# A change to a kernel

A Trainium2 kernel in raw Bass. Each change is traced through the code before it is run; then its result is given, and at the end why.

## The inputs

From the reference program:

~~~python
D_MODEL = 1024
BATCH = 1
SEQ = 1024
DEPTH = 1
SSM_GROUP = 16
SSM_STATE = 64
SSM_WIDTH = D_MODEL // 2
SSM_GROUPS = SSM_WIDTH // SSM_GROUP
HEAD_DIM = 64
ATTN_PATTERNS = ((128, 1), (512, 4), (2048, 16))
N_PATTERNS = len(ATTN_PATTERNS)
HEADS_PER_PATTERN = (D_MODEL // 2) // HEAD_DIM
N_ATTN_HEADS = N_PATTERNS * HEADS_PER_PATTERN
ATTN_WIDTH = N_ATTN_HEADS * HEAD_DIM
ATTN_OUT = HEADS_PER_PATTERN * HEAD_DIM
BLOCK = 128
N_IN = SSM_WIDTH + 3 * ATTN_WIDTH + 2 * D_MODEL
D_FF = 2816
CONV_WIDTH = 3
EPS = 1e-6
kernel_name = "hybrid_s5_dilated_attn_convffn"
_drawn_inputs = setup_inputs
def setup_inputs(seed: int = 0) -> dict:
    key = jax.random.key(seed)
    ks = jax.random.split(key, 24)
    f32 = jnp.float32
    def nrm(k, shape, scale):
        return jax.random.normal(k, shape, f32) * scale
    gp = (DEPTH, SSM_GROUPS, SSM_STATE)
    return {
        'x': nrm(ks[0], (BATCH, SEQ, D_MODEL), 1.0),
        'norm_mix_g': 1.0 + nrm(ks[1], (DEPTH, D_MODEL), 0.02),
        'w_in': nrm(ks[2], (DEPTH, D_MODEL, N_IN), D_MODEL ** -0.5),
        'ssm_lambda_re': -0.5 * jnp.exp(nrm(ks[3], gp, 0.05)),
        'ssm_lambda_im': jnp.broadcast_to(jnp.pi * jnp.arange(SSM_STATE, dtype=f32), gp) + nrm(ks[4], gp, 0.01),
        'ssm_log_dt': jax.random.uniform(ks[5], (DEPTH, SSM_GROUPS), f32, math.log(1e-3), math.log(1e-1)),
        'ssm_b_re': nrm(ks[6], (DEPTH, SSM_GROUPS, SSM_STATE, SSM_GROUP), (2 * SSM_GROUP) ** -0.5),
        'ssm_b_im': nrm(ks[7], (DEPTH, SSM_GROUPS, SSM_STATE, SSM_GROUP), (2 * SSM_GROUP) ** -0.5),
        'ssm_c_re': nrm(ks[8], (DEPTH, SSM_GROUPS, SSM_GROUP, SSM_STATE), SSM_STATE ** -0.5),
        'ssm_c_im': nrm(ks[9], (DEPTH, SSM_GROUPS, SSM_GROUP, SSM_STATE), SSM_STATE ** -0.5),
        'ssm_d': nrm(ks[10], (DEPTH, SSM_WIDTH), 1.0),
        'glu_w_val': nrm(ks[11], (DEPTH, SSM_WIDTH, D_MODEL), SSM_WIDTH ** -0.5),
        'glu_w_gate': nrm(ks[12], (DEPTH, SSM_WIDTH, D_MODEL), SSM_WIDTH ** -0.5),
        'q_norm_g': 1.0 + nrm(ks[13], (DEPTH, HEAD_DIM), 0.02),
        'k_norm_g': 1.0 + nrm(ks[14], (DEPTH, HEAD_DIM), 0.02),
        'w_attn_up': nrm(ks[15], (DEPTH, ATTN_OUT, D_MODEL), ATTN_OUT ** -0.5),
        'w_out': nrm(ks[16], (DEPTH, D_MODEL, D_MODEL), D_MODEL ** -0.5),
        'norm_ffn_g': 1.0 + nrm(ks[17], (DEPTH, D_MODEL), 0.02),
        'ffn_w_gate': nrm(ks[18], (DEPTH, D_MODEL, D_FF), D_MODEL ** -0.5),
        'ffn_w_up': nrm(ks[19], (DEPTH, D_MODEL, D_FF), D_MODEL ** -0.5),
        'ffn_conv_w': nrm(ks[20], (DEPTH, CONV_WIDTH, D_FF), CONV_WIDTH ** -0.5),
        'ffn_conv_b': nrm(ks[21], (DEPTH, D_FF), 0.01),
        'ffn_w_down': nrm(ks[22], (DEPTH, D_FF, D_MODEL), D_FF ** -0.5),
    }
def setup_inputs(seed=0):
    import zlib
    import numpy as np
    out = dict(_drawn_inputs(seed))
    spreads = {}
    factors = {'norm_mix_g': 6.747,
     'ssm_lambda_re': 8.0,
     'ssm_lambda_im': 2.804,
     'ssm_log_dt': 2.904,
     'ssm_b_re': 3.929,
     'ssm_b_im': 3.977,
     'ssm_c_re': 3.93,
     'ssm_c_im': 4.009,
     'q_norm_g': 8.0,
     'k_norm_g': 8.0,
     'norm_ffn_g': 3.701,
     'ffn_conv_b': 8.0}
    for name, (base, spread) in spreads.items():
        noise = np.random.default_rng([zlib.crc32(name.encode()), seed]).standard_normal(out[name].shape)
        drawn = base * np.exp(spread * noise) if base else spread * noise
        out[name] = __import__('jax').numpy.asarray(drawn.astype(out[name].dtype))
    for name, factor in factors.items():
        out[name] = (out[name] * factor).astype(out[name].dtype)
    return out
~~~

## The kernel

This version passes the check below. Parts that the changes do not touch are left out, as marked.

~~~python
from contextlib import ExitStack
import numpy as np
import concourse.bass as bass
from concourse import mybir
F32 = mybir.dt.float32
F32R = mybir.dt.float32r
ALU = mybir.AluOpType
ACT = mybir.ActivationFunctionType
P = 128
T = 1024
D = 1024
KC = D // P
HT = 512
# ... lines 14 to 29 left out
NF = FF // P
# ... lines 31 to 44 left out
NK = NF // 2
STEPS = 7 * NK
# ... lines 47 to 54 left out
        self.eng, self.sem, self.base, self.n = eng, sem, 0, 0
    def link(self, ins):
        self.n += 1
        ins.then_inc(self.sem, 1)
        self.eng.wait_ge(self.sem, self.base + self.n)
# ... lines 60 to 65 left out
def bass_hybrid_block(nc, xT, wblocks, wup, masks, consts, gmix, gffn, gqk, lam, bmat, cmat, dsk, cw, smallc, out):
    ctx = ExitStack()
    with ctx:
        def sem(name):
            return ctx.enter_context(nc.semaphore(name))
# ... lines 71 to 78 left out
        wsum_scr = nc.dram_tensor("wsum_scr", [2, NK, P, T], F32).ap()
# ... lines 80 to 84 left out
        ident, blk_ones, ones = cst_s[:, 0], cst_s[:, 1], cst_s[:, 2]
# ... lines 86 to 98 left out
        with ExitStack() as s:
            sb = tensors(s)
            a12 = sb("a12", [P, 4, HT])
# ... lines 102 to 133 left out
        with ExitStack() as s:
            sb = tensors(s)
            qkv_t = [[sb(f"{x}{g}", [P, T]) for x in ("qn", "kn", "vv")] for g in range(2)]
            sp = sb("sp", [P, 4, 2, 256])
            ptr = sb("ptr", [P, 2, HT])
# ... lines 139 to 192 left out
        with ExitStack() as s:
# ... lines 194 to 200 left out
            ws = [sb("ws0", [P, 2, T])]
            sg2 = sb("sg2", [P, 2, HT])
            t2 = sb("t2", [P, 2, HT])
            ws.append(sb("ws1", [P, 2, T]))
# ... lines 205 to 250 left out
        bank = [ctx.enter_context(nc.psum_tensor(f"bank{i}", [P, HT], F32)) for i in range(8)]
        b_proj, b_nb, b_s, b_t, b_o = bank[0:2], bank[2], bank[3:5], bank[5], bank[6:8]
# ... lines 253 to 262 left out
        sql_done, ones_done = sem("sql_done"), sem("ones_done")
        pev, sq_done, ss_done, rn_done, nrm_done = (sem(x) for x in ("pev", "sq_done", "ss_done", "rn_done", "nrm_done"))
        vt_done, vev_done = sem("vt_done"), sem("vev_done")
        s_done, smx_done, exp_done, t_done, tev, pv_done = (sem(x) for x in ("s_done", "smx_done", "exp_done", "t_done", "tev", "pv_done"))
        mask_in = [sem(f"mask_in{g}") for g in range(NPAT)]
        st_copied, st_out, new_in, wgt_in, wgt_exp, wgt_done, wgt_out = (
            sem(x) for x in ("st_copied", "st_out", "new_in", "wgt_in", "wgt_exp", "wgt_done", "wgt_out"))
        o_raw = sem("o_raw")
        mt_done, d_read, ab_in, merged = (sem(x) for x in ("mt_done", "d_read", "ab_in", "merged"))
        pool_dma, u_out = sem("pool_dma"), sem("u_out")
        o_in, osplit = [sem(f"o_in{i}") for i in range(HP - 1)], sem("osplit")
        sg_done, zb_done = sem("sg_done"), sem("zb_done")
        zb_out = [sem(f"zb_out{i}") for i in range(2)]
        bc_in, tb_done, gt_done, gp_done = sem("bc_in"), sem("tb_done"), sem("gt_done"), sem("gp_done")
        tr_done, w1_done, kt_done, m_in = (sem(x) for x in ("tr_done", "w1_done", "kt_done", "m_in"))
        u_in, rt_in, v_done, state_done, y_done, y_ev, y_out = (
            sem(x) for x in ("u_in", "rt_in", "v_done", "state_done", "y_done", "y_ev", "y_out"))
        mm_zero = sem("mm_zero")
        y_in, ydu, yg_done, ysplit_hi, ysplit = [sem(f"y_in{i}") for i in range(HP)], sem("ydu"), sem("yg_done"), sem("ysplit_hi"), sem("ysplit")
        sga_done, sgt_done, zb_in, z_done = (sem(x) for x in ("sga_done", "sgt_done", "zb_in", "z_done"))
        zs_hi, zs_lo = sem("zs_hi"), sem("zs_lo")
        t2_done, kt_ev, ln_done = sem("t2_done"), sem("kt_ev"), sem("ln_done")
        xr_in = [sem(f"xr_in{i}") for i in range(2)]
        x1_done, x1_out = sem("x1_done"), sem("x1_out")
        hx_done, hhi_done, h_lo = sem("hx_done"), sem("hhi_done"), sem("h_lo")
        cv_done, gelu_done, ff_done = (sem(x) for x in ("cv_done", "gelu_done", "ff_done"))
        gs_done, tap_done = sem("gs_done"), sem("tap_done")
        tsc_done, tadd_done, thi_done, tlo_done = (sem(x) for x in ("tsc_done", "tadd_done", "thi_done", "tlo_done"))
        t_in = [sem(f"t_in{i}") for i in range(2)]
        pair_in = [sem(f"pair_in{i}") for i in range(2)]
        hi_p, lo_p, prod = sem("hi_p"), sem("lo_p"), sem("prod")
# ... lines 294 to 300 stand in the diff
        down_used, down_tile, down_snap, down_read = (sem(x) for x in ("down_used", "down_tile", "down_snap", "down_read"))
        acc_done = sem("acc_done")
        out_ready, out_done = sem("out_ready"), sem("out_done")
        def fbank(p, w, h):
            return bank[4 * (1 - p) + 2 * w + h][:]
        def quarter_of(k, part):
            return bt[:, 2 * (k // 4):2 * (k // 4) + 2, part, k % 4, :]
        def pbank(i):
            return bank[(i + 3) % 8][:]
        piece = {i: (qhi[:, i - 1], qlo[:, i - 1]) if i <= 3 else (phi[:, i - 4], plo[:, i - 4]) for i in range(1, SLOTS + 1)}
        def weights(u_par):
            w = pair[1 - u_par]
            return {I_A11: w[:, 0, 0:HT], I_A12: w[:, 0, HT:], "A21": w[:, 1, 0:HT], I_A22: w[:, 1, HT:],
                    I_S1: st[:, S_1], I_S2: st[:, S_2], I_S4: st[:, S_4], I_S3: st[:, S_3]}
        def conv_w(f2, p):
            return cws[:].rearrange("p (a b) c -> p b a c", b=2)[:, p, f2, :]
        def dbank(q, m):
            return bank[(3, 4, 5, 6) [m] if q % 2 == 0 else (7, 0, 1, 2)[m]][:]
        def down_weight(t):
            q, c = divmod(t, NK)
            if q in (M_1, M_2, M_4):
                rows = wblocks[116 + c + (NK if q != M_1 else 0)]
            else:
                rows = wsum_scr[0 if q in (M_6, M_7) else 1, c]
            return half(rows, 1 if q in (M_4, M_7, M_5) else 0)
        def b_part(c, k, h):
            return half(ff[:, c + NK * k, :], h)
        def down_act(t):
            q, c = divmod(t, NK)
            return b_part(c, *{M_1: (0, 0), M_2: (1, 0), M_6: (0, 0), M_7: (0, 1), M_5: (0, 1), M_4: (1, 0), M_3: (1, 1)}[q])
        def x1_part(d, m, h):
            return half((x1a, x1b)[d][:, m, :], h)
        def half(ap, h):
            return ap[:, h * HT:(h + 1) * HT]
# ... lines 335 to 338 left out
        def natural(ap, g, h):
            dil = DIL[g]
            v = ap.rearrange("p (i r) -> p r i", r=dil)
            return half(ap, h).rearrange("p (r i) -> p r i", r=1) if dil == 1 else v[:, h * dil // 2:(h + 1) * dil // 2, :]
# ... lines 343 to 351 left out
        def keys(g, s):
            return 0 if (g == 0 and s > 0) or (g == 1 and s % 2) else P
# ... lines 354 to 367 left out
        def _(sp_):
# ... lines 369 to 474 left out
                if not last:
                    sp_.wait_ge(gp_done, it + 1)
                    load_bc(it + 1)
                if not first:
                    load(b + 2, wblocks[B_E1 + 2 * it + 1], 0)
                    load(b + 3, wup[2 * it + 1], 1, HT)
                if not last:
                    load(b + 4, wblocks[B_E1 + 2 * it + 2], 0)
                    load(b + 5, wup[2 * it + 2], 1, HT)
                else:
                    load(b + 4, wblocks[48], 0)
                    load(b + 5, wblocks[49], 1)
                for p in range(2):
                    if last and p == 1:
                        sp_.wait_ge(y_done, 2 * HP)
                        for q in range(HP):
                            load_y(q)
                    sp_.wait_ge(zb_done, 4 * it + 2 * p + 4)
                    sp_.dma_start(zb_scr[2 * it + p], zb[p][:]).then_inc(zb_out[p], 16)
            def load_y(q):
                sp_.wait_ge(y_out, 16 * CH * (q + 1))
                sp_.dma_start(uraw[:, q, :], u_scr.rearrange("(q c) t -> q c t", c=P)[q]).then_inc(y_in[q], 16)
                sp_.dma_start(yraw[:, q, :], y_scr.rearrange("(q c) t -> q c t", c=P)[q]).then_inc(y_in[q], 16)
            e1(0, first=True)
            with sp_.Fori(1, 3) as it:
                e1(it)
            e1(3, last=True)
            def load_rows(c):
                if c >= 2:
                    sp_.wait_ge(ws_out[c % 2], 32 * (c // 2))
# ... lines 505 to 511 stand in the diff
            sp_.wait_ge(osplit, HP)
            for m in range(KC):
                load(B_E2 + m + 2, wblocks[50 + m], m % 2)
                if m:
                    load_rows(m - 1)
                if m > 1:
                    store_sums(m - 2)
            for p in range(2):
                sp_.wait_ge(zb_out[p], 64)
            for m in range(KC):
                sp_.wait_ge(z_done, 2 * m + 2)
                sp_.dma_start(zb2[:], zb_scr[m]).then_inc(zb_in, 16)
                load(B_VG + m + 2, wblocks[58 + m], m % 2)
                if KC - 1 + m < NK:
                    load_rows(KC - 1 + m)
                if KC - 2 + m < NK:
                    store_sums(KC - 2 + m)
            def save_x1(m):
                sp_.wait_ge(x1_done, 2 * (m + 1) + 4)
                sp_.dma_start(x1_scr[m], x1[:, m % XR, :]).then_inc(x1_out, 16)
            sp_.wait_ge(z_done, 2 * KC + 2)
            for p in range(2):
                sp_.dma_start(xin[:, p, :], xT[p]).then_inc(xr_in[p], 16)
            for m in range(2, KC):
                load(B_F + m, wblocks[64 + m], m % 2)
                save_x1(m - 2)
                sp_.dma_start(xin[:, m % 2, :], xT[m]).then_inc(xr_in[m % 2], 16)
            load(B_G, wblocks[72], 0)
            def load_t(c, i):
                sp_.dma_start(tbuf[c % 2][:, i, :], x1_scr[c + 4 * i]).then_inc(t_in[c % 2], 16)
# ... lines 542 to 563 left out
            for i in range(2):
                sp_.wait_ge(ws_out[i], 32 * ((NK + 1 - i) // 2))
# ... lines 566 to 580 left out
            def load_ff(g, rows, h=None):
                for f in rows:
                    x, y = ff[:, f, :], ff_scr[f]
                    if h is not None:
                        x, y = half(x, h), half(y, h)
# ... lines 586 to 590 left out
            def load_x1r(d, h, m):
                sp_.dma_start(x1_part(d, m, h), half(x1_scr[4 * d + m], h)).then_inc(x1r_in[2 * d + h], 16)
            def store_out(n, d, h, tile):
                m = (n - 4) // 2 if 4 <= n < 12 else n % 4
                sp_.wait_ge(out_ready, n + 1)
                sp_.dma_start(half(out[4 * d + m], h), tile).then_inc(out_done, 16)
# ... lines 597 to 616 left out
            store_ff(NK - 1, 1)
            for p in range(2):
                sp_.wait_ge(ff_out[p], 16 * NK)
# ... lines 620 to 633 left out
            for m in range(4):
                store_out(4 + 2 * m, 1, 1, s17[:, m, :])
                store_out(5 + 2 * m, 0, 1, a12[:, m, :])
# ... lines 637 to 640 left out
        def _(pool):
            chain = Chain(pool, pool_c)
            def lo(n, par, cols=1024):
                pool.wait_ge(hi_done, n + 1)
                pool.tensor_tensor(wlo[par][:, 0:cols], raw[par][:, 0:cols], whi[par][:, 0:cols].bitcast(F32),
                                   ALU.subtract).then_inc(lo_done, 1)
            link, tt = chain.link, pool.tensor_tensor
            def cmul(dr, di, ar, ai, br, bi, tmp):
                link(tt(dr, ar, br, ALU.mult))
                link(tt(tmp, ai, bi, ALU.mult))
                link(tt(dr, dr, tmp, ALU.subtract))
# ... lines 652 to 671 left out
            def ssm_ratio():
# ... lines 673 to 681 left out
                link(tt(pr[:, 11], pr[:, 11], pr[:, 9], ALU.subtract))
# ... lines 683 to 808 left out
                    tb_table(it + 1)
                lo(b + 3, 1, HT)
                lo(b + 4, 0)
                if not last:
                    pool.wait_ge(y_done, 2 * it + 2)
                    g_table(it + 1)
                    gp_table(it + 1)
            lo(B_E1 + 2, 0, HT)
            lo(B_E1 + 3, 1, HT)
            pool.wait_ge(kt_done, 1)
            tb_table(1)
            lo(B_E1 + 4, 0)
            pool.wait_ge(y_done, 2)
            g_table(1)
            gp_table(1)
            with pool.Fori(1, 3) as it:
                chain.enter(it - 1, 9)
                e1(it)
            chain.leave(2)
            e1(3, last=True)
            pool.sem_inc(z_done, 2)
            def weight_sums(c):
                pool.wait_ge(ws_in[c % 2], 32 * (c // 2 + 1))
                a11, a21, a12, a22 = (half(ws[c % 2][:, k, :], d) for k in range(2) for d in range(2))
                link(tt(a22, a21, a22, ALU.add))
                link(tt(a21, a11, a21, ALU.subtract))
                link(tt(a11, a22, a11, ALU.subtract))
                tt(a12, a12, a11, ALU.subtract).then_inc(ws_done, 1)
            for m in range(KC):
                lo(B_E2 + m + 1, (m + 1) % 2)
                if m > 1:
# ... lines 840 to 847 stand in the diff
                    pool.wait_ge(sga_done, 2 * m + h + 1)
                    pool.wait_ge(t2_done, 2 * m + h + 3)
                    chain.link(pool.tensor_tensor(t2[:, h, :], t2[:, h, :], z, ALU.mult))
                    pool.tensor_tensor(z, t2[:, h, :], half(zb2[:], h), ALU.add).then_inc(z_done, 1)
            def add_squares(k, p):
                pool.wait_ge(xsq_done, KC + 2 * k + 2)
                pool.wait_ge(acc_done, k)
                pool.tensor_tensor(ssq[:], ssq[:], sqb1[:, p, :], ALU.add).then_inc(acc_done, 1)
            pool.sem_inc(acc_done, 1)
            lo(B_F + 1, 1)
            lo(B_F + 2, 0)
            with pool.Fori(1, KC // 2) as m2:
                lo(B_F + 2 * m2 + 1, 1)
                add_squares(2 * m2 - 1, 1)
                lo(B_F + 2 * m2 + 2, 0)
                add_squares(2 * m2, 0)
            lo(B_G + 1, 1)
            lo(B_G + 2, 0)
            lo(B_G + 3, 1)
            def rest(i, u, u_par):
                pool.wait_ge(hi_p, SLOTS * u + i)
                pool.tensor_tensor(piece[i][1], weights(u_par)[i], piece[i][0].bitcast(F32), ALU.subtract).then_inc(lo_p, 1)
            for i in range(1, SLOTS + 1):
                rest(i, 0, 0)
            for i in range(1, SLOTS + 1):
                rest(i, 1, 1)
            with pool.Fori(1, NU // 2) as i2:
                for p in range(2):
                    for i in range(1, SLOTS + 1):
                        rest(i, 2 * i2 + p, p)
            for t in range(STEPS):
                pool.wait_ge(dw_hi, t + 1)
                pool.tensor_tensor(dwlo[:, t % RING, :], dw_raw[:, t % RING, :], dwhi[:, t % RING, :].bitcast(F32),
                                   ALU.subtract).then_inc(dw_lo, 1)
        @block.tensor
        def _(pe):
            def mm3(ps, par, w0, k_list, hi, lo_, h, start, stop):
                for k in k_list:
                    c = w0(k)
                    a, b, x, y = whi[par][:, c:c + P], wlo[par][:, c:c + P], half(hi[:, k, :], h), half(lo_[:, k, :], h)
# ... lines 888 to 899 left out
            def first():
                pe.wait_ge(cst_in, 16)
                for i in range(NWARM):
                    nc.tensor.matmul(b_o[1][:, 0:2 * P], ident, cst_s[:, 1:3], start=True, stop=True)
                for k in range(KC + LAG):
# ... lines 905 to 920 left out
                    if k == KC - 1:
                        pe.wait_ge(xadd_done, KC - 1)
                        for h, bk in enumerate((b_t, b_nb)):
                            nc.tensor.matmul(bk[:], ones, half(utmp[:].rearrange("p j k -> p (j k)"), h),
# ... lines 925 to 948 left out
            def slot(n, g, b, a, ag, hp):
                par0 = {0: 0, 1: 1, 2: 0}.get(g)
                for j in range(12):
# ... lines 952 to 965 left out
                    if a is not None:
                        if j in (0, 1):
                            if j == 0:
                                if a:
                                    pe.wait_ge(st_copied, a)
                                pe.wait_ge(ln_done, 4 * a + 4)
                                pe.wait_ge(pev, vgroups(ag, hp))
                            else:
                                pe.wait_ge(vev_done, 2 * a + 1)
                            for c in range(4):
                                last = nc.tensor.transpose(b_nb[:, c * P:(c + 1) * P], vt[:, (4 * j + c) * P:(4 * j + c + 1) * P], ident)
                            last.then_inc(vt_done, 1)
                    if n is not None and j in (3, 5, 7, 9):
                        gi = (j - 3) // 2
                        if gi == 0:
                            pe.wait_ge(vev_done, 2 * a + 2)
                        elif gi == 3:
                            pe.wait_ge(st_copied, a + 1)
                        else:
                            pe.wait_ge(ln_done, 4 * n + gi)
                        sum_squares(n, gi)
                    if a is not None:
                        if j in (0, 2, 4, 6):
                            if j == 0:
                                pe.wait_ge(nrm_done, 4 * a + 4)
                            else:
                                pe.wait_ge(smx_done, 4 * a + j // 2)
                            for s_ in (j, j + 1):
                                s0 = keys(ag, s_)
                                for x in range(2):
                                    r = slice(DH * x, DH * (x + 1))
                                    last = nc.tensor.matmul(b_s[x][:, 256 * (s_ % 2) + s0:256 * (s_ % 2) + 256],
# ... lines 998 to 1003 stand in the diff
                                    pe.wait_ge(vev_done, 2 * a + 2)
                                if a and s_ % 4 == 0:
                                    pe.wait_ge(d_read, 2 * a + s_ // 4)
                                pe.wait_ge(tev, 8 * a + s_ + 1)
                                k0 = keys(ag, s_) // P
                                for x in range(2):
                                    r = slice(DH * x, DH * (x + 1))
                                    for kb in range(k0, 2):
                                        c = (2 * x + kb) * P
# ... lines 1013 to 1028 stand in the diff
                        nc.tensor.transpose(b_nb[0:32, 0:P], sd[:].rearrange("p i x s -> p (i x s)"), ident).then_inc(mt_done, 1)
            def vgroups(ag, hp):
                return 20 * hp + {0: 6, 1: 12, 2: 18}[ag]
            stage_a(pe, first, slot, ublock)
            def tables(it, first=False):
                pe.wait_ge(tb_done, it + 1)
                if not first:
                    pe.wait_ge(y_ev, 2 * it)
                for sub in range(2):
                    for q4 in range(4):
                        gl = 4 * sub + q4
                        last = nc.tensor.transpose(bank[4 + sub][:, q4 * P:(q4 + 1) * P], tb[:, gl].rearrange("p n c -> p (n c)"), ident)
                    last.then_inc(tr_done, 1)
            def taps(it):
                pe.wait_ge(gt_done, it + 1)
                for sub in range(2):
                    for q4 in range(4):
                        gl = 4 * sub + q4
                        last = nc.tensor.matmul(bank[6 + sub][0:GC, q4 * P:(q4 + 1) * P], tb[:, gl, 0, :],
                                                gg[:, gl, 0:CH].rearrange("p n c -> p (n c)"), start=True, stop=True)
                last.then_inc(kt_done, 1)
            def chunk_inputs(it):
                pe.wait_ge(w1_done, 2 * it + 2)
                pe.wait_ge(kt_ev, it + 1)
                pe.wait_ge(u_in, 16 * CH * (it + 1))
                for sub in range(2):
                    for q4 in range(4):
                        gl = 4 * sub + q4
                        nc.tensor.matmul(bank[4 + 2 * sub][:, q4 * P:(q4 + 1) * P], w1[:, gl], uu[:, gl], start=True, stop=True)
                        last = nc.tensor.matmul(bank[5 + 2 * sub][:, q4 * P:(q4 + 1) * P], w1p[:, gl], uu[:, gl], start=True, stop=True)
                    last.then_inc(v_done, 1)
# ... lines 1060 to 1102 left out
            pe.wait_ge(tev, 8 * 12)
# ... lines 1104 to 1181 left out
            for h in range(2):
                nc.tensor.matmul(bank[2 + h][:], ones, half(ssq[:], h), start=True, stop=False)
            for h in range(2):
                pe.wait_ge(xsq_done, KC + 2 * KC - 1 + h)
                nc.tensor.matmul(bank[2 + h][:], ones, half(sqb1[:, 1, :], h), start=False, stop=True).then_inc(ssx_done, 1)
# ... lines 1187 to 1248 left out
            def down_tile_mm(t, m):
                q, c = divmod(t, NK)
# ... lines 1251 to 1256 left out
                last = nc.tensor.matmul(ps, b, x, start=False, stop=c == NK - 1)
                if c == NK - 1 and m < 3:
# ... lines 1259 to 1275 left out
        def _(act):
# ... lines 1277 to 1300 left out
            def rms(rs, banks, n):
                for h in range(2):
                    act.wait_ge(ssx_done, n + h + 1)
                    chain.link(act.activation(half(rs[:], h), banks[h][:], ACT.Ln, scale=1.0 / D, bias=epsc))
                    act.activation(half(rs[:], h), half(rs[:], h), ACT.Exp, scale=-0.5).then_inc(rs_done, 1)
# ... lines 1306 to 1324 left out
            def first():
# ... lines 1326 to 1329 left out
                rms(rs0, (b_t, b_nb), 0)
# ... lines 1331 to 1340 left out
            def slot(n, g, b, a, ag, hp):
                for j in range(12):
# ... lines 1343 to 1346 left out
                    if a is not None and 2 <= j < 10:
                        s_ = j - 2
                        act.wait_ge(t_done, 8 * a + s_ + 1)
                        src, dst = (x.rearrange("p (h q) -> p h q", h=2)[:, :, keys(ag, s_):] for x in (b_t[:], ptr[:, s_ % 2, :]))
                        act.activation(dst, src, ACT.Copy).then_inc(tev, 1)
# ... lines 1352 to 1358 left out
                    if a is not None and j in (0, 2, 4, 6):
                        act.wait_ge(smx_done, 4 * a + j // 2 + 1)
                        for s_ in (j, j + 1):
                            s0 = keys(ag, s_)
                            for x in range(2):
                                last = act.activation(sp[:, s_ % 4, x, s0:], sp[:, s_ % 4, x, s0:], ACT.Exp,
                                                      bias=negm[:, x, s_:s_ + 1], accum_out=den[:, x, s_:s_ + 1])
                            last.then_inc(exp_done, 1)
# ... lines 1367 to 1376 left out
            def sigmoid_b(it, p, h):
                act.wait_ge(gpre, 4 * it + 2 * p + h + 1)
                act.activation(half(zb[p][:], h), half(zb[p][:], h), ACT.Sigmoid).then_inc(sg_done, 1)
# ... lines 1380 to 1438 left out
            for m in range(KC):
                for h in range(2):
                    act.wait_ge(gpre, 2 * KC + 2 * m + h + 1)
                    act.activation(half(zt[:, m, :], h), half(zt[:, m, :], h), ACT.Sigmoid).then_inc(sga_done, 1)
# ... lines 1443 to 1451 left out
            for k in range(KC):
# ... lines 1453 to 1455 left out
                for h in range(2):
                    if k >= 3 and h == 0:
                        act.wait_ge(acc_done, k - 1)
                    act.activation(half((sqb1[:, k % 2, :] if k else ssq[:]), h), half(x1[:, k % XR, :], h), ACT.Square).then_inc(xsq_done, 1)
# ... lines 1460 to 1485 left out
            def down_act_hi(t):
                q, c = divmod(t, NK)
# ... lines 1488 to 1495 left out
            def snap(m):
                act.wait_ge(*((down_tile, m + 1) if m < 3 else (down_used, NK)))
# ... lines 1498 to 1565 left out
            for t in range(RING, STEPS):
                down_act_hi(t)
                down_weight_hi(t)
                if 0 <= t - RING - NK < 4:
                    snap(t - RING - NK)
        @block.vector
        def _(dve):
# ... lines 1573 to 1615 left out
            for k in range(KC):
                dve.wait_ge(hhi_done, k + 1)
                V.scalar_tensor_tensor(hlo[:, k, :], x0[:, k, :], gm[:, k:k + 1], hhi[:, k, :].bitcast(F32),
                                       ALU.mult, ALU.subtract).then_inc(h_lo, 1)
# ... lines 1620 to 1628 left out
            def evict_u(hp, n, h):
# ... lines 1630 to 1632 left out
                TT(utmp[:].rearrange("p j k -> p k j")[:, h * NCH // 2:(h + 1) * NCH // 2, :],
                   b_proj[h][:].rearrange("p (k j) -> p k j", j=CH), half(rs0[:], h).rearrange("p (k j) -> p k j", j=CH),
# ... lines 1635 to 1638 left out
            def merge_max(a, ag, hp):
# ... lines 1640 to 1644 left out
                link(TT(up, rn_, nn, ALU.subtract))
# ... lines 1646 to 1664 left out
                if ag == 0:
                    if h == 0:
                        dve.wait_ge(pool_dma, 16 * (hp + 1))
                    V.tensor_copy(natural(num[:, :], ag, h), split2(b_o[h][:], ag)).then_inc(d_read, 1)
                    return
                m = merge_no(hp, ag)
                if a == LAST:
                    dve.wait_ge(o_raw, h + 1)
                else:
                    dve.wait_ge(merged, 2 * m + h + 1)
                dve.wait_ge(ab_in, 32 * (m + 1))
                weighed = split2(t_num[:, h, :], ag)
                TT(weighed, weighed if a == LAST else split2(b_o[h][:], ag), natural(ab[:, 1, :], ag, h), ALU.mult).then_inc(d_read, 1)
            def gate_in(it, p, h, bk=None):
                dve.wait_ge(groups, 2 * (B_E1 + (4 * it + 2 * p if not isinstance(it, int) or it else p)) + h + 1)
                if not isinstance(it, int) or it:
                    dve.wait_ge(zb_out[p], 16 * it)
                TT(half(zb[p][:], h), (bk or bank[h])[:], half(rs0[:], h), ALU.mult).then_inc(gpre, 1)
            def evict(g, b, gi, ps):
                dve.wait_ge(groups, 2 * (b + gi // 2) + gi % 2 + 1)
                dst = (qn[g], kn[g], vt)[gi // 2]
                src, rs = (x.rearrange("p (i r) -> p i r", r=DIL[g]) for x in (ps[:], half(rs0[:], gi % 2)))
                TT(by_residue(dst[:, :], g, gi % 2), src, rs, ALU.mult).then_inc(pev, 1)
            def square_lo(n, gi):
                dve.wait_ge(sq_done, 4 * n + gi + 1)
                if n or gi:
                    dve.wait_ge(ss_done, 4 * n + gi)
                TT(sql[:], sq[:, gi % 2, :], sqh[:, gi % 2, :].bitcast(F32), ALU.subtract).then_inc(sql_done, 1)
            def first():
                dve.wait_ge(cst_in, 16)
                V.tensor_copy(ones_r[:], blk_ones).then_inc(ones_done, 1)
                dve.wait_ge(rs_done, 2)
                evict(0, 0, 0, b_proj[0])
                evict(0, 0, 1, b_proj[1])
                hi(3, 1, need=4)
                evict(0, 0, 2, b_s[0])
                evict(0, 0, 3, b_s[1])
                square_lo(0, 0)
                evict(0, 0, 4, b_o[0])
                square_lo(0, 1)
                square_lo(0, 2)
                evict(0, 0, 5, b_o[1])
                square_lo(0, 3)
                dve.wait_ge(const_in, 16 * 2)
            def slot(n, g, b, a, ag, hp):
                par0 = {0: 0, 1: 1, 2: 0}.get(g)
                for j in range(12):
                    if n is not None and j % 4 == 0 and (j or a is None):
                        k = j // 4
                        hi(b + k + 1, (par0 + k + 1) % 2, need=2 * (b + k))
                    if n is not None and a is not None and j == 1:
                        evict(g, b, 0, b_proj[0])
                    if n is not None and j in (2, 4, 6, 8):
                        square_lo(n, j // 2 - 1)
                    if a is not None and j < 2:
                        dve.wait_ge(vt_done, 2 * a + j + 1)
                        V.tensor_copy(vv[ag][:, 4 * j:4 * j + 4, :].rearrange("p c d -> p (c d)"), b_nb[:]).then_inc(vev_done, 1)
                    if a and ag != 1 and j == 0:
                        merge_max(a - 1, (ag + 2) % 3, hp - (ag == 0))
                    if a is not None and j in (0, 2, 4, 6):
                        if j == 0:
                            dve.wait_ge(mask_in[ag], 16 * (hp + 1))
                            if a:
                                dve.wait_ge(mt_done, a)
                        dve.wait_ge(s_done, 4 * a + j // 2 + 1)
                        dve.sem_inc(waits, 1)
                        dve.wait_ge(h_lo, KC)
                        for s_ in (j, j + 1):
                            s0 = keys(ag, s_)
                            for x in range(2):
                                last = V.tensor_tensor_reduce(out=sp[:, s_ % 4, x, s0:], in0=b_s[x][:, 256 * (s_ % 2) + s0:256 * (s_ % 2) + 256],
                                                              in1=mask[ag][:, x, s0:], scale=1.0, scalar=-3e38, op0=ALU.add, op1=ALU.max,
                                                              accum_out=mx[:, s_ % 2, x:x + 1])
                        link(last)
# ... lines 1739 to 1760 left out
                if n is None:
                    for q in range(HP - 1):
# ... lines 1763 to 1770 left out
                        TT(olo[:, q, :], o_st[:, q % 2, :], ohi[:, q, :].bitcast(F32), ALU.subtract).then_inc(osplit, 1)
# ... lines 1772 to 1775 left out
            TT(olo[:, HP - 1, :], num[:], ohi[:, HP - 1, :].bitcast(F32), ALU.subtract).then_inc(osplit, 1)
            link(V.memset(zz[:, :, 0], 0.0))
            def gated(it, p, block):
                for h in range(2):
# ... lines 1780 to 1782 left out
                    TT(half(zb[p][:], h), bank[2 + h][:], half(zb[p][:], h), ALU.mult).then_inc(zb_done, 1)
# ... lines 1784 to 1802 left out
            def y_lo(q):
                dve.wait_ge(ysplit_hi, q + 1)
                TT(ylo[:, q, :], gt[:, q % 2, :], yhi[:, q, :].bitcast(F32), ALU.subtract).then_inc(ysplit, 1)
# ... lines 1806 to 1813 left out
                scan(it)
                hi(b + 3, 1, HT, need=2 * (b + 2))
                gate_in(it, 1, 0)
                hi(b + 4, 0, need=2 * (b + 3))
                gate_in(it, 1, 1)
                gated(it, 1, b + 3)
            hi(B_E1 + 3, 1, HT, need=2 * (B_E1 + 2))
            rotate(0, [0])
            gated(0, 0, B_E1 + 2)
            rotate(0, [1])
            hi(B_E1 + 4, 0, need=2 * (B_E1 + 3))
            scan(0)
            gated(0, 1, B_E1 + 3)
            with dve.Fori(1, 3) as it:
                chain.enter(it - 1, 5)
                e1(it)
            chain.leave(2)
            e1(3)
            def z_lo(k):
                dve.wait_ge(zs_hi, k + 1)
                TT(hlo[:, k, :], zt[:, k, :], hhi[:, k, :].bitcast(F32), ALU.subtract).then_inc(zs_lo, 1)
            def gate_a_in(m, h):
                dve.wait_ge(groups, G_E2 + 2 * m + h + 1)
                TT(half(zt[:, m, :], h), bank[h][:], half(rs0[:], h), ALU.mult).then_inc(gpre, 1)
            for m in range(KC):
                hi(B_E2 + m + 1, (m + 1) % 2, need=G_E2 + 2 * m)
                gate_a_in(m, 0)
                gate_a_in(m, 1)
                if m == 0:
                    for q in range(HP):
                        y_du(q)
# ... lines 1845 to 1852 stand in the diff
                    dve.wait_ge(sgt_done, 2 * m + h + 1)
                    dve.wait_ge(z_done, 2 * m + h + 1)
                    TT(t2[:, h, :], bank[2 + h][:], sg2[:, h, :], ALU.mult).then_inc(t2_done, 1)
            z_lo(KC - 1)
            dve.wait_ge(ws_out[0], 32 * ((NK + 1) // 2))
            for m in range(KC):
                if m < KC - 1:
                    hi(B_F + m + 1, (m + 1) % 2, need=G_F + 2 * m)
                else:
                    hi(B_G, 0, need=G_F + 2 * m)
                dve.wait_ge(xr_in[m % 2], 16 * (m // 2 + 1))
                if m >= XR:
                    dve.wait_ge(x1_out, 16 * (m - XR + 1))
                    dve.wait_ge(xsq_done, KC + 2 * (m - XR) + 2)
                for h in range(2):
                    dve.wait_ge(groups, G_F + 2 * m + h + 1)
                    TT(half(x1[:, m % XR, :], h), bank[2 * (m % 2) + h][:], half(xin[:, m % 2, :], h), ALU.add).then_inc(x1_done, 1)
                if m == KC - 1:
                    hi(B_G + 1, 1, need=G_G)
                dve.wait_ge(hhi_done, KC + m + 1)
                V.scalar_tensor_tensor(quarter_of(m, 1), x1[:, m % XR, :].rearrange("p (h t) -> p h t", h=2), gf[:, m:m + 1],
                                       quarter_of(m, 0).bitcast(F32), ALU.mult, ALU.subtract).then_inc(h_lo, 1)
            link(V.memset(gbuf[:, :, 0:2], 0.0))
            def t_adds(c):
                dve.wait_ge(tsc_done, c + 1)
                b11, b12, b21, b22 = (tbuf[c % 2][:, i, h * HT:(h + 1) * HT] for i in range(2) for h in range(2))
                link(TT(b22, b22, b12, ALU.subtract))
                link(TT(b12, b12, b11, ALU.subtract))
                link(TT(b11, b11, b22, ALU.add))
                TT(b21, b21, b11, ALU.subtract).then_inc(tadd_done, 1)
            def t_lo(c):
                dve.wait_ge(thi_done, c + 1)
                for i in range(2):
                    last = TT(tlo[:, 2 * i:2 * i + 2, c, :], tbuf[c % 2][:, i, :].rearrange("p (h t) -> p h t", h=2),
                              thi[:, 2 * i:2 * i + 2, c, :].bitcast(F32), ALU.subtract)
                last.then_inc(tlo_done, 1)
            def s_adds(i2, p, first=False):
# ... lines 1890 to 1897 left out
                TT(st[:, S_3], w[I_A11], w["A21"], ALU.subtract).then_inc(s_added, 1)
                dve.wait_ge(s_added, 4 * u + 1)
                TT(st[:, S_2], st[:, S_1], w[I_A11], ALU.subtract).then_inc(s_added, 1)
                dve.wait_ge(s_added, 4 * u + 3)
                TT(st[:, S_4], w[I_A12], st[:, S_2], ALU.subtract).then_inc(s_added, 1)
# ... lines 1903 to 1911 left out
            def gate_evict(p):
                gr = G_G + 4 * p
                for h in range(2):
                    dve.wait_ge(groups, gr + h + 1)
                    last = TT(gbuf[:, p, 2 + h * HT:2 + (h + 1) * HT], fbank(p, 0, h), half(rs1[:], h), ALU.mult)
                last.then_inc(gs_done, 1)
            def up_evict(p):
                activated(0, p)
                for h in range(2):
                    dve.wait_ge(groups, G_G + 4 * p + 2 + h + 1)
                    TT(half(ffo[p][:], h), half(cv[:], h), fbank(p, 1, h), ALU.mult).then_inc(ff_done, 1)
            def finish_unit(i2, p):
# ... lines 1924 to 1928 left out
                TT(half(ffo[p][:], 1), half(cv[:], 1), pbank(I_S1), ALU.mult).then_inc(ff_done, 1)
                dve.wait_ge(cdone, SUMS * u + N_C21)
                TT(half(ffo[p][:], 0), half(cv[:], 0), pbank(I_A22), ALU.mult).then_inc(ff_done, 1)
            def unit(i2, p, first=False, last=False):
# ... lines 1933 to 1951 left out
                TT(g[0], pbank(I_A12), half(rs1[:], 0), ALU.mult).then_inc(cdone, 1)
# ... lines 1953 to 1965 left out
                TT(g[1], pbank(I_S4), half(rs1[:], 1), ALU.mult).then_inc(cdone, 1)
# ... lines 1967 to 1971 left out
            def down_act_lo(t):
                dve.wait_ge(da_hi, t + 1)
                TT(dalo[:, t % RING, :], down_act(t), dahi[:, t % RING, :].bitcast(F32), ALU.subtract).then_inc(da_lo, 1)
            def quarters(c):
                return [b_part(c, k, h) for k in range(2) for h in range(2)]
            def sums_3_2(c):
# ... lines 1978 to 1981 left out
                link(TT(b12, b22, b12, ALU.subtract))
                TT(b11, b11, b12, ALU.add).then_inc(da_sum, 1)
            def sum_4(c):
                b11, b12, b21, b22 = quarters(c)
                dve.wait_ge(da_sum, c + 1)
                TT(b21, b21, b11, ALU.subtract).then_inc(da_sum4, 1)
            def sum_1(c):
                b11, b12, b21, b22 = quarters(c)
                dve.wait_ge(da_lo, NK * M_7 + c + 1)
                TT(b12, b22, b11, ALU.subtract).then_inc(da_sum5, 1)
            def product_in(q, m):
                dve.wait_ge(*((down_tile, 3 * q + m + 1) if m < 3 else (down_used, NK * (q + 1))))
            def tile_11(m):
# ... lines 1995 to 2000 left out
                link(TT(osb[:, m, :], osb[:, m, :], half(rs1[:], 0), ALU.mult))
                TT(osb[:, m, :], osb[:, m, :], x1_part(0, m, 0), ALU.add).then_inc(out_ready, 1)
            def partial_3(m):
                product_in(M_3, m)
                TT(a12[:, m, :], s17[:, m, :], dbank(M_3, m), ALU.add).then_inc(down_read, 1)
            def partial_6(m):
                product_in(M_6, m)
                dve.wait_ge(down_read, 4 + m + 1)
                link(TT(a12[:, m, :], a12[:, m, :], dbank(M_6, m), ALU.add))
# ... lines 2010 to 2014 left out
            def scaled(dst, src, d, h, m):
# ... lines 2016 to 2018 left out
                link(TT(dst[:, m, :], src[:, m, :], half(rs1[:], h), ALU.mult))
                link(TT(dst[:, m, :], dst[:, m, :], x1_part(d, m, h), ALU.add))
            def tiles_22_12(m):
# ... lines 2022 to 2024 left out
                link(TT(osb[:, m, :], dbank(M_5, m), half(rs1[:], 1), ALU.mult))
                TT(s17[:, m, :], s17[:, m, :], osb[:, m, :], ALU.add).then_inc(out_ready, 1)
                TT(a12[:, m, :], a12[:, m, :], osb[:, m, :], ALU.add).then_inc(out_ready, 1)
            def tile_21(m):
                product_in(M_4, m)
                link(TT(osb[:, 4 + m, :], dbank(M_4, m), half(rs1[:], 0), ALU.mult))
# ... lines 2031 to 2059 left out
            for c in range(NK):
# ... lines 2061 to 2063 left out
            for m in range(4):
# ... lines 2065 to 2067 left out
                at.setdefault(51 + 2 * m, []).append((scaled, a12, a12, 0, 1, m))
# ... lines 2069 to 2157 left out
~~~

## The check

Each version is built for the chip and then run in the instruction-level simulator with its race detector on. The run must end, and the outputs must be finite and agree with the reference within bounds. A version can fail by a data race, a semaphore race, a deadlock, NaN or inf, wrong values, a read of memory that it has not written, or a refusal by the build. The simulator fills memory that was never written with NaN and refuses most reads of bytes that still belong to an earlier tile. The race detector takes semaphore waits and drains, with what follows from them, as order. Queue order serves between TensorE's matmuls and transposes, except in the row-tile case below; on another engine it does not order a compute instruction's write after an earlier compute instruction's read, whatever the distance. It also counts as data races, when nothing orders them, two engines on one PSUM bank and 32-partition quadrant, reads included; two matmuls from different row tiles of one tiling mode into one bank and quadrant; and two Pool instructions in which different Q7 cores both read or both write the same 16 partitions, the cores being counted from each operand's start partition. A wait on an engine's compute instruction covers its earlier compute instructions. Most reads of SBUF or PSUM bytes last written under another tensor's name are refused, padding included.

## Change 1, to the kernel above

~~~diff
--- before.py
+++ after.py
@@ -294,7 +294,7 @@
         copied, cdone, s_added = sem("copied"), sem("cdone"), sem("s_added")
         ff_out = [sem(f"ff_out{i}") for i in range(2)]
         ff_in, ff_in0 = o_in + y_in + mask_in, [16] * (HP - 1) + [32] * HP + [16 * HP] * NPAT
-        ws_in, ws_done, ws_out = [sem(f"ws_in{i}") for i in range(2)], sem("ws_done"), [sem(f"ws_out{i}") for i in range(2)]
+        ws_in, ws_done, ws_done2, ws_out = [sem(f"ws_in{i}") for i in range(2)], sem("ws_done"), sem("ws_done2"), [sem(f"ws_out{i}") for i in range(2)]
         dw_in, x1r_in = x_in[0:RING], x_in[RING:KC]
         dw_hi, dw_lo, da_hi, da_lo, da_sum, da_sum5, da_sum4 = (
             sem(x) for x in ("dw_hi", "dw_lo", "da_hi", "da_lo", "da_sum", "da_sum5", "da_sum4"))
@@ -505,7 +505,7 @@
                 for k in range(2):
                     sp_.dma_start(ws[c % 2][:, k, :], wblocks[116 + NK * k + c]).then_inc(ws_in[c % 2], 16)
             def store_sums(c):
-                sp_.wait_ge(ws_done, c + 1)
+                sp_.wait_ge(*((ws_done, c + 1) if c < KC - 2 else (ws_done2, c - KC + 3)))
                 for k in range(2):
                     sp_.dma_start(wsum_scr[k, c], ws[c % 2][:, k, :]).then_inc(ws_out[c % 2], 16)
             sp_.wait_ge(state_done, HP)
@@ -840,8 +840,6 @@
                     weight_sums(m - 2)
             for m in range(KC):
                 lo(B_VG + m + 1, (m + 1) % 2)
-                if KC - 2 + m < NK:
-                    weight_sums(KC - 2 + m)
                 pool.wait_ge(zb_in, 16 * (m + 1))
                 for h in range(2):
                     z = half(zt[:, m, :], h)
@@ -998,6 +996,16 @@
                                                             qn[ag][r, s_ * P:(s_ + 1) * P],
                                                             kn[ag][r, (s_ - 1) * P + s0:(s_ + 1) * P], start=True, stop=True)
                             last.then_inc(s_done, 1)
+                        if 2 <= j < 10:
+                            s_ = j - 2
+                            pe.wait_ge(exp_done, 8 * a + s_ + 1)
+                            if a or s_:
+                                pe.wait_ge(tev, 8 * a + s_)
+                            for x in range(2):
+                                for kb in range(keys(ag, s_) // P, 2):
+                                    c = (2 * x + kb) * P
+                                    last = nc.tensor.transpose(b_t[:, c:c + P], sp[:, s_ % 4, x, kb * P:(kb + 1) * P], ident)
+                            last.then_inc(t_done, 1)
                         if j in (4, 6, 8, 10):
                             for s_ in (j - 4, j - 3):
                                 if s_ == 0:
@@ -1013,16 +1021,6 @@
                                         last = nc.tensor.matmul(b_o[s_ // 4][r, (s_ % 4) * P:(s_ % 4 + 1) * P], vv[ag][:, s_ - 1 + kb, r],
                                                                 ptr[:, s_ % 2, c:c + P], start=kb == k0, stop=kb == 1)
                                 last.then_inc(pv_done, 1)
-                        if 2 <= j < 10:
-                            s_ = j - 2
-                            pe.wait_ge(exp_done, 8 * a + s_ + 1)
-                            if a or s_:
-                                pe.wait_ge(tev, 8 * a + s_)
-                            for x in range(2):
-                                for kb in range(keys(ag, s_) // P, 2):
-                                    c = (2 * x + kb) * P
-                                    last = nc.tensor.transpose(b_t[:, c:c + P], sp[:, s_ % 4, x, kb * P:(kb + 1) * P], ident)
-                            last.then_inc(t_done, 1)
                     if a is not None and j == 8:
                         pe.wait_ge(exp_done, 8 * a + 8)
                         pe.wait_ge(ln_done, 4 * n + 3 if n is not None else 48)
@@ -1845,8 +1843,17 @@
                 if m in (1, 2):
                     y_lo(2 * m - 2)
                     y_lo(2 * m - 1)
+            def weight_sums(c):
+                dve.wait_ge(ws_in[c % 2], 32 * (c // 2 + 1))
+                a11, a21, a12, a22 = (half(ws[c % 2][:, k, :], d) for k in range(2) for d in range(2))
+                link(TT(a22, a21, a22, ALU.add))
+                link(TT(a21, a11, a21, ALU.subtract))
+                link(TT(a11, a22, a11, ALU.subtract))
+                TT(a12, a12, a11, ALU.subtract).then_inc(ws_done2, 1)
             for m in range(KC):
                 hi(B_VG + m + 1, (m + 1) % 2, need=G_VG + 4 * m)
+                if KC - 2 + m < NK:
+                    weight_sums(KC - 2 + m)
                 if m:
                     z_lo(m - 1)
                 for h in range(2):
~~~

### Trace

1. The hunks in order.
 - Semaphore line: adds `ws_done2`.
 - `store_sums(c)`: waits on `ws_done` for c < 6, otherwise on `ws_done2` at c - 5.
 - Pool VG loop: drops `weight_sums(KC - 2 + m)`.
 - PE `slot`, first part: puts the transposes of `sp` into `b_t` (`t_done`) ahead of the PV matmuls, which read `ptr` and `vv` into `b_o` (`pv_done`).
 - PE `slot`, second part: removes those transposes from behind the PV matmuls.
 - DVE: defines `weight_sums` on `ws`, incrementing `ws_done2`, and calls it in the VG loop.

2. Counts of the sums. FF = 2816 gives NF = 22, NK = 11. The Pool E2 loop runs `weight_sums(m - 2)` for m = 2..7, so c = 0..5 and `ws_done` ends at 6. `store_sums` for c = 0..5 waits for 1..6. DVE runs c = 6 + m for m = 0..4, so `ws_done2` ends at 5, and stores c = 6..10 wait for 1..5. First, middle and last values match, and each semaphore has a single incrementing engine.

3. Can DVE and SP block each other over the rows? Row 6 is loaded in SP's E2 trip m = 7 by `load_rows(m - 1)`, before any VG wait, so DVE's c = 6 can start. Row 7 is loaded in SP's VG trip 0 after `z_done` >= 2, which `pool.sem_inc(z_done, 2)` supplies. Store 6 then needs `ws_done2` = 1 from DVE trip 0. SP trip 1 needs `z_done` >= 4, which needs Pool trip 0 and `t2_done` from DVE trip 0. Of the rows, DVE trip 1 needs only row 7, issued in SP trip 0. DVE trip 4 needs row 10, issued in SP trip 3. No cycle appears in the printed waits.

4. Memory order on `ws`. Each DVE sum begins with `dve.wait_ge(ws_in[c % 2], 32 * (c // 2 + 1))`; for c = 6 that is 128, the full count of four loads of two rows. A reload waits `ws_out[c % 2]` at 32 * (c // 2), so earlier stores have read the slot. The dependent adds go through `link`, which waits after each; the last one's increment is what the store waits for. Operands are fp32 SBUF tensors, legal on VectorE. Closed.

5. Now the PE reorder at j = 4 in one `a`. Before: scores for 4 and 5, PV for s = 0 and 1, then the transposes of s = 2. After: transposes of s = 2 with `last.then_inc(t_done, 1)` reaching 8a + 3, and only then PV for s = 0 and 1. Do the transposes still have their inputs? They wait `exp_done` 8a + 3, made by ACT's exponentials at its j = 2, and `tev` 8a + 2, so `b_t` has been read by the s = 1 copy. Closed.

6. Does anything now wait in a circle? PV for s = 0 waits `vev_done`, `d_read` and `tev` 8a + 1, while the moved transposes wait for values whose printed sources, ACT's j = 2 exponentials and s = 1 copy, do not need this PV. None of the printed lines closes a loop.

7. Who writes `ptr` next? ACT at j = 4 has s_ = 2: `act.wait_ge(t_done, 8 * a + s_ + 1)`, followed by `act.activation(dst, src, ACT.Copy)` with dst in `ptr[:, s_ % 2, :]`, slot 0. PV for s = 0 reads `ptr[:, s_ % 2, c:c + P]`, also slot 0. What keeps the copy behind that read? In the earlier order, `t_done` = 8a + 3 came from a PE instruction after PV s = 0, so the wait covered the read. Now that increment precedes the PV, and covers only PE work before it.

8. Does another wait close it? The printed copy block waits on `t_done` alone; `pv_done` is not waited on there. Four ACT lines at the top of the j loop are left out, so a wait there cannot be excluded. PV's own `tev` wait of 8a + 2 is met before the s = 2 copy and does not hold the copy back. The Trainium skill's overview states that engines run in parallel and synchronise only through semaphores.

9. Other trips. At j = 6, transposes of s = 4 release an ACT write of slot 0 before PV s = 2 reads it; at j = 8, s = 6 against PV s = 4. Odd s survive: s = 3 is transposed at j = 5, after PV s = 1 at j = 4. At j = 10 no transposes exist, so PV 6 and 7 are unaffected. The fault recurs three times for each `a`, from the first attention slot onward.

10. Ranking: the moved sums hold together in counts and order. The reordered transposes leave ACT's overwrite of `ptr` slot 0 unordered with PE's read on the printed lines. It comes in the attention phase, well before the sums. Overwritten probabilities could also give wrong values, but the detector would report the unordered pair first. The forecast is a data race on `ptr`.

Verdict before the run: it fails with a data race (chance of passing: 4 in 100).

### Result

The version failed with a data race.

~~~text
RaceCondition: Single-core race (core 0)
WRITE(ptr) without proper synchronization with prior op READ(ptr) which is PE instruction #255, but this WRITE is only synchronized with PE instructions through #254.
Prior Instruction I-2668 :  PE Matmult wait:S[tev]>=1 out=[dt.float32@bank6_set:[[512, 64], [1, 128]]] in=[dt.float32@ptr_set+128:[[1024, 128], [1, 128]], dt.float32@vv0_set:[[1024, 128], [1, 64]]] start_tensor_calc=True stop_tensor_calc=True tile_size=(128, 64) tile_position=(0, 0) 
Current Instruction I-9755 : ACT Activation wait:S[t_done]>=3 out=[dt.float32@ptr_set:[[1024, 128], [1, 512]]] in=[dt.float32@bank5_set:[[512, 128], [1, 512]], 0, 1, 0] func=ActivationFunctionType.Copy  update:S[tev]++1
~~~

## Trying a fix

Steps 7 and 8 found this fault. PE #255 is PV s = 0 reading `ptr` into bank6; ACT's `t_done` >= 3 covers only #254, the last moved transpose. A repair must order each later copy behind PV s_ - 2; ACT waiting on `pv_done` keeps the reorder.

~~~diff
--- before.py
+++ after.py
@@ -1346,4 +1346,6 @@
                         s_ = j - 2
                         act.wait_ge(t_done, 8 * a + s_ + 1)
+                        if s_ >= 2:
+                            act.wait_ge(pv_done, 8 * a + s_ - 1)
                         src, dst = (x.rearrange("p (h q) -> p h q", h=2)[:, :, keys(ag, s_):] for x in (b_t[:], ptr[:, s_ % 2, :]))
                         act.activation(dst, src, ACT.Copy).then_inc(tev, 1)
~~~

PV s_ - 2 raises `pv_done` to 8a + s_ - 1, so the copy follows the last read of its slot; s = 0 and 1 follow the previous slot's PV through `t_done`. The new wait could deadlock, but PV s_ - 2 needs only earlier copies, and the old `t_done` demanded as much. A left-out wait relying on the old PE order, or a fault in the moved sums, is the remaining risk. A pass is likely. Chance of passing: 87 in 100.

The patched version passed the check.

The run confirms the added `pv_done` wait under the check; the patched version was not run on a chip. It cures the fault and keeps the whole change, giving up the unsafe overlap of a copy with PV s_ - 2. At s_ = 3, 5 and 7 the wait adds nothing to `t_done`. The forecast's "needs only earlier copies" is false: PV also waits for `vev_done` at s = 0 and, from a = 1 on, `d_read` at s = 0 and 4.

## Why change 1 failed

The deciding rule is the check's: semaphore waits give order, and a wait on a compute instruction covers that engine's earlier compute instructions, not its later ones. Before the change PV for s = 0 and 1 stood ahead of the `t_done` increment, so that wait covered their reads; the Trainium skill's TensorE page says matmuls complete in program order.

A chip is exposed too: the skill's overview page calls unsynced access a real hazard. PV may still be reading slot 0, or may not have started, while ACT overwrites its probabilities; whether values change depends on timing (not run).

The trace in hindsight. The forecast before the first run was right, and step 7 decided it.

Step 8 has one false number: "PV's own `tev` wait of 8a + 2". PV for s = 0 waits `8 * a + s_ + 1`, which is 8a + 1; 8a + 2 belongs to s = 1. The conclusion stands, since neither waits for the s = 2 copy.

Step 8 left open the four unprinted ACT lines; the message settles that nothing there orders the pair. The patched version keeps the moved sums, so steps 2 to 4 hold under the check. It also keeps the moved transposes, and its run ends, which agrees with steps 5 and 6.

To carry over. When a producer's increment moves ahead of other work on the same engine, list every buffer that the waiting engine then reads or overwrites. Check whether the work left behind still writes it, or still reads what is overwritten, and whether another wait orders the two. Here `t_done` signalled both that `b_t` was full and, by its place in the queue, that the `ptr` slot was free.
